# A change to a kernel

A Trainium2 kernel in Tile. Each change is traced through the code before it is run; then its result is given, and at the end why.

## The inputs

From the reference program:

~~~python
D_MODEL = 1024
BATCH = 1
SEQ = 512
DEPTH = 2
CTX_LEN = 256
GRID_W = 64
EPS = 1e-6
ROPE_BASE = 10000.0
ROT_DIM = 64
Q_BLOCK = 128
DA_HEADS = 4
DA_HEAD_DIM = ROT_DIM
DA_V_DIM = 2 * DA_HEAD_DIM
DA_QK_COLS = DA_HEADS * 2 * DA_HEAD_DIM
DA_WIDTH = DA_HEADS * DA_V_DIM
SSD_HEADS = 8
SSD_HEAD_DIM = 64
SSD_INNER = SSD_HEADS * SSD_HEAD_DIM
SSD_GROUPS = 2
SSD_STATE = 128
SSD_CONV = 5
SSD_CHUNK = 128
SSD_XBC = SSD_INNER + 2 * SSD_GROUPS * SSD_STATE
MLA_HEADS = 4
MLA_Q_LORA = 384
MLA_KV_LORA = 256
MLA_NOPE = 128
MLA_ROPE = ROT_DIM
MLA_V = 128
MLA_WIDTH = MLA_HEADS * MLA_V
HY_WIDTH = 512
HY_ORDER = 2
HY_SHORT = 3
HY_EMB = 33
HY_HIDDEN = 64
HY_TARGET = 1e-2
HY_DECAY_SHORT = 0.3
HY_DECAY_LONG = 1.5
N_BRANCH = 4
COLS_DA = 2 * DA_QK_COLS + DA_WIDTH
COLS_SSD = SSD_INNER + SSD_XBC + 2 * SSD_HEADS
COLS_MLA = MLA_Q_LORA + MLA_KV_LORA + MLA_ROPE
COLS_HY = (HY_ORDER + 1) * HY_WIDTH
COLS_GATE = N_BRANCH * D_MODEL
~~~

The reference program's inputs, by name, type and shape:

~~~text
x: float32 [1, 512, 1024]
c: float32 [1, 1024]
ctx: float32 [1, 256, 1024]
c_ctx: float32 [1024]
mod_w: float32 [2, 1024, 6144]
mod_b: float32 [2, 6144]
norm_mix_pre: float32 [2, 1024]
norm_mix_post: float32 [2, 1024]
norm_ffn_pre: float32 [2, 1024]
norm_ffn_post: float32 [2, 1024]
w_in: float32 [2, 1024, 9424]
da_lambda: float32 [2, 4, 64]
da_subln: float32 [2, 128]
ssd_conv_w: float32 [2, 5, 1024]
ssd_conv_b: float32 [2, 1024]
ssd_a_log: float32 [2, 2, 8]
ssd_dt_bias: float32 [2, 2, 8]
ssd_d: float32 [2, 8]
ssd_norm: float32 [2, 512]
mla_q_norm: float32 [2, 384]
mla_w_uq: float32 [2, 384, 768]
mla_kv_norm: float32 [2, 256]
mla_w_ukv: float32 [2, 256, 1024]
hy_conv_w: float32 [2, 3, 1536]
hy_conv_b: float32 [2, 1536]
hy_w1: float32 [2, 33, 64]
hy_b1: float32 [2, 64]
hy_freq1: float32 [2, 64]
hy_w2: float32 [2, 64, 64]
hy_b2: float32 [2, 64]
hy_freq2: float32 [2, 64]
hy_w3: float32 [2, 64, 2048]
hy_bias: float32 [2, 2, 512]
w_br_da: float32 [2, 512, 1024]
w_br_ssd: float32 [2, 512, 1024]
w_br_mla: float32 [2, 512, 1024]
w_br_hy: float32 [2, 512, 1024]
w_out: float32 [2, 1024, 1024]
ffn_w1: float32 [2, 1024, 2816]
ffn_w3: float32 [2, 1024, 2816]
ffn_w2: float32 [2, 2816, 1024]
~~~

## The kernel

This version passes the check below. Parts that the changes do not touch are left out, as marked.

~~~python
import bisect
import heapq
import math
from contextlib import ExitStack
import numpy as np
import concourse.bacc as bacc
import concourse.bass as bass
import concourse.tile as tile
from concourse import mybir
F32 = mybir.dt.float32
F32R = mybir.dt.float32r
I32 = mybir.dt.int32
# ... lines 13 to 15 left out
PSUM = bass.MemoryType.PSUM
DRAM = bass.MemoryType.DRAM
D = 1024
NLAT = 512
NCTX = 256
T = NLAT + NCTX
NTB = T // 128
# ... lines 23 to 39 left out
CTX = (NLAT, T)
# ... lines 41 to 46 left out
class Plan:
    LAT = {"V": 128.0, "S": 135.0, "G": 100.0, "T": 197.0, "D": 0.0}
    LAT_PE = {"V": 240.0, "S": 190.0, "G": 200.0, "T": 0.0, "D": 0.0}
# ... lines 50 to 52 left out
    BIAS = {"V": 1.7, "S": 1.0, "G": 1.0, "T": 1.0, "D": 1.0}
# ... lines 54 to 56 left out
    WARM_FROM = 600.0
    WARM_PART = 0.7
    class Engine:
        def __init__(self, plan, name):
            self.plan, self.name = plan, name
        def __getattr__(self, method):
            return lambda *args, **kw: self.plan.record([(e, method, args, kw) for e in self.name])
# ... lines 64 to 73 left out
    def pool(self, name, bufs=1, **kw):
        self.pools[name] = kw
        dry = self.tc.tile_pool(name=name, bufs=bufs, **kw).__enter__()
        return Plan.Pool(self, dry, name, bufs)
    class Pool:
        def __init__(self, plan, dry, name, bufs):
            self.plan, self.dry, self.name, self.bufs = plan, dry, name, bufs
        def tile(self, shape, dtype, tag=None, name=None, bufs=None):
            kw = dict(tag=tag) if tag else {}
            t = self.dry.tile(shape, dtype, name=name, bufs=bufs or self.bufs, **kw)
            self.plan.tiles[t.name] = self.name, list(shape), dtype, name
# ... lines 85 to 89 left out
    def region(ap):
        dims = list(ap.ap)
        if ap.space == DRAM:
            lo = hi = ap.offset
            for st, n in dims:
                lo, hi = lo + min(0, st * (n - 1)), hi + max(0, st * (n - 1))
            return 0, 1, lo, hi + 1
        ps, np_ = dims[0]
        p0, f = divmod(ap.offset, ps) if ps else (0, ap.offset)
        lo = hi = f
        for st, n in dims[1:]:
# ... lines 101 to 106 left out
    def cols(ap):
        n = 1
        for _, c in list(ap.ap)[1:]:
            n *= c
        return n
    def cost(self, eng, method, writes, reads, kw):
        n = self.cols(writes[0])
        if method == "dma_start":
            c = 4
            for _, k in list(writes[0].ap):
                c *= k
            return (1050.0 if eng == "G" else 60.0), c
        wide = [self.cols(r) for r in reads]
        if eng == "T":
            load = 0.836 * self.cols(kw.get("lhsT", reads[0]))
            if "tile_position" in kw:
                return 0.5 * n, 0
            if reads[0].dtype != F32:
                return max(0.417 * n + 2.5, load), 0
            return max(0.834 * n + 2, load) * (1 if method == "transpose" else 2), 0
        if eng == "V":
            n = max([n] + wide)
            if method == "reciprocal":
                return 69 + 6.25 * n, 0
            fast = method in ("tensor_scalar", "tensor_copy") and all(r.space != PSUM for r in reads)
            return 69 + n * (0.52 if fast else 1.042) + (60 if n > 4 and min(wide, default=n) == 1 else 0), 0
        if eng == "S":
            scalars = sum(isinstance(kw.get(k), bass.AP) for k in ("scale", "bias", "accum_out"))
            return (51 if reads[0].space == PSUM else 94) + 0.834 * n + 93 * scalars, 0
        if method == "tensor_scalar":
            return 260 + 3.33 * n, 0
        return 60 + n * (2.3 if len(reads) > 1 else 1.2), 0
    def record(self, calls):
        eng, method, args, kw = calls[0]
        key = (args[0].name, args[0].offset if method == "matmul" and "tile_position" not in kw else -1) if eng == "T" else None
        acc, costs = [], {}
        for eng, method, args, kw in calls:
            writes = [args[0]] + ([kw["accum_out"]] if "accum_out" in kw else [])
            reads = [v for v in list(args[1:]) + [v for k, v in kw.items() if k != "accum_out"] if isinstance(v, bass.AP)]
            costs[eng], move = self.cost(eng, method, writes, reads, kw)
            acc += [(False, r.name) + self.region(r) for r in reads] + [(True, w.name) + self.region(w) for w in writes]
        pr = set()
        for w, name, p0, p1, f0, f1 in acc:
            for e in self.hist.get(name, ()):
# ... lines 151 to 164 left out
        for w, name, p0, p1, f0, f1 in acc:
            op[3][name] = True
            keep = [e for e in self.hist.get(name, ()) if not (w and p0 <= e[1] and e[2] <= p1 and f0 <= e[3] and e[4] <= f1)]
# ... lines 168 to 171 left out
    def schedule(self):
        for o in self.ops:
            o[3] = [t for t in o[3] if t in self.tag]
        seq, best = list(range(len(self.ops))), None
        for k, seed in enumerate(self.PASSES):
            time, order, slot, gap = self.one_pass(seq, k % 2 == 1, seed)
            if k % 2 == 0 and (best is None or time < best[0]):
                best = time, order, slot, gap
            seq = [i for i, _ in order][::-1]
        self.time, self.order, self.slot, self.gap = best
    def one_pass(self, seq, back, seed):
# ... lines 183 to 199 left out
        for i, o in enumerate(ops):
            for t in o[3]:
                first.setdefault(t, i)
                last[t] = i
                users[t] = users.get(t, 0) + 1
# ... lines 205 to 209 left out
        slots = {g: list(range(c))[::-1] for g, c in self.cap.items()}
# ... lines 211 to 220 left out
        freed, gap = {}, {}
        cand, dirty = {}, set("VSGTD")
        def fits(i):
# ... lines 224 to 227 left out
            for t in new:
                g = self.tag[t]
                k, f = want.get(g, (0, 0))
# ... lines 231 to 240 left out
        def wake(g, t=None):
            seen = set() if slots[g] else set("VSGTD")
            for r in list(parked[g]):
# ... lines 244 to 251 left out
                    dirty.update(ops[i][0])
        def eta(e, i):
            t = max(free[e], now, ready[i])
            for r in avail[e]:
                if r >= rank[i]:
                    break
                j = at[r]
                if ready[j] <= t and len(ops[j][0]) == 1:
                    t += ops[j][0][e]
            return t + ops[i][0][e] * self.BIAS[e]
        def better(e, i):
            t = max(free[e], now, ready[i]) + ops[i][0][e] * self.BIAS[e]
            return any(eta(o, i) < t for o in ops[i][0] if o != e)
        while len(order) < n:
            for e in [e for e in "VSGTD" if e in dirty]:
                best = None
                t0 = max(free[e], now)
                for r in list(avail[e]):
                    i = at[r]
                    s = max(ready[i], t0, lanes[-self.LANES] if e == "D" else 0.0)
                    if (best is None or s < best[0]) and fits(i) and not (len(ops[i][0]) > 1 and better(e, i)):
                        best = (s, r)
                        if s <= t0:
                            break
                cand[e] = best and best + (e,)
            best = min((c for c in cand.values() if c is not None), default=None)
            if events and (best is None or events[0][0] <= best[0]):
                t, tile_ = heapq.heappop(events)
                now = max(now, t)
                g = self.tag[tile_]
                slots[g].append(slot[tile_])
                freed[g, slot[tile_]] = t
                if last[tile_] >= front:
                    occ[g][front:last[tile_] + 1] -= 1
                dirty = set("VSGTD")
                wake(g)
                continue
            s, r, eng = best
            i = at[r]
            costs, move, _, tiles = ops[i]
            now = max(now, s)
            for e in costs:
                avail[e].remove(r)
            idle, free[eng] = free[eng], s + costs[eng]
            end = free[eng]
            if move:
                dma = max(dma, end + 0.5 * self.DMA_LAT) + move / self.DMA_RATE
                end = dma + 0.5 * self.DMA_LAT
                lanes.append(end)
            order.append((seq[i], eng))
            done[i] = 1
            dirty = {"V", "S", "G"} if eng in "VSG" else {eng}
            for t in tiles:
                g = self.tag[t]
                if t not in slot:
                    slot[t] = slots[g].pop()
                    idle = max(idle, freed.get((g, slot[t]), 0.0))
                    occ[g][front:first[t]] += 1
                    dirty = set("VSGTD")
                    wake(g, t)
                users[t] -= 1
                if not users[t]:
                    heapq.heappush(events, (end + self.LAT[eng], t))
            if eng == "T" and s > idle:
                gap[seq[i]] = s - idle
            for j in succ[i]:
                need[j] -= 1
                ready[j] = max(ready[j], end + (self.LAT_PE if "T" in ops[j][0] else self.LAT)[eng])
                if not need[j]:
                    for e in ops[j][0]:
                        bisect.insort(avail[e], rank[j])
                        dirty.add(e)
            if i == front:
                while front < n and done[front]:
                    front += 1
                dirty = set("VSGTD")
                if front < n:
                    for t in ops[front][3]:
                        wake(self.tag[t])
        return max(free.values()), order, slot, gap
# ... lines 332 to 347 stand in the diff
        real = {}
        def tensor(name, dtype):
            if (name, dtype) not in real:
                p, shape, dt, nm = self.tiles[name]
                if name not in real:
                    kw = dict(tag=f"{self.tag[name][1]}{self.slot[name]}") if name in self.tag else {}
                    real[name] = pools[p].tile(shape, dt, name=nm, **kw)
                real[name, dtype] = real[name].bitcast(dtype).tensor
            return real[name, dtype]
        def place(v):
            if isinstance(v, bass.AP) and v.name in self.tiles:
                return bass.AP(tensor(v.name, v.dtype), v.offset, v.ap)
            return v
        with ExitStack() as ctx:
            pools = {n: ctx.enter_context(tc.tile_pool(name=n, bufs=1, **kw)) for n, kw in self.pools.items()}
            for name, (_, _, dtype, _) in self.tiles.items():
                if name not in self.tag:
                    tensor(name, dtype)
            with tc.manual_schedule():
                for i, e in self.order:
                    if e == "T" and self.gap.get(i, 0.0) > self.WARM_FROM:
                        self.warm_up(i, tensor, engines[e])
                    for c in self.ops[i][2]:
                        _, method, args, kw = c[e]
                        getattr(engines[e], method)(*map(place, args), **{k: place(v) for k, v in kw.items()})
def trace(plan: Plan, a: dict, out: bass.AP, dbg=None, depth=2):
    V, S, G, PE, SP = (plan.engines[e] for e in "VSGTD")
    const = plan.pool("const")
    pers = plan.pool("pers")
    wpool = plan.pool("wpool", 3)
    pU = plan.pool("pU", 39)
    pW = plan.pool("pW", 19)
    sm = plan.pool("sm", 2)
    psS = plan.pool("psS", 2, space=PSUM)
    psA = plan.pool("psA", 4, space=PSUM)
    dram = plan.pool("dram", space=DRAM)
    def size(shape):
        n = 1
        for d in shape[1:]:
            n *= d
        return n
    def tU(name, shape=(128, T), dt=F32):
        assert size(shape) <= 768, shape
        return pU.tile(list(shape), dt, tag="U", name=name)
    def tW(name, shape=(128, 512), dt=F32):
        assert size(shape) <= 512, shape
        return pW.tile(list(shape), dt, tag="W", name=name)
    def t1(name, shape=(128, 256), dt=F32):
        assert size(shape) <= 256, shape
        return sm.tile(list(shape), dt, tag="s1", name=name, bufs=6)
    def tS(name="pS"):
        return psS.tile([128, 1024], F32, tag="S", name=name)
    def tA(name="pA"):
        return psA.tile([128, 512], F32, tag="A", name=name)
    def tB(name, segs):
        return [(s0, s1, tA(name)) for s0, s1 in segs]
    def blocks(tbs):
        tbs = list(tbs)
        return [tbs[i:i + 4] for i in range(0, len(tbs), 4)]
    def f32(ap):
        return ap.bitcast(F32)
    def r32(ap):
        return ap.bitcast(F32R)
    def show(name, ap, sl=None):
        if dbg is not None and name in dbg:
            SP.dma_start(dbg[name] if sl is None else dbg[name][sl], ap)
    def run(steps):
        for s in steps:
            s()
    def weave(main, side, mode=0):
        if not main or not side or mode:
            run(side + main if mode == 1 else main + side)
            return
        main, side = list(main), list(side)
        done = 0
        for i, m in enumerate(main):
            m()
            upto = (i + 1) * len(side) // len(main)
            while done < upto:
                side[done]()
                done += 1
        run(side[done:])
    def zip_steps(x, y):
        out_ = []
        for i in range(max(len(x), len(y))):
            out_ += list(x[i:i + 1]) + list(y[i:i + 1])
        return out_
    def stagger(items, lag=1, order=None):
        items = list(items)
        steps = []
        depth_ = max(len(i) for i in items)
        for t in range(len(items) + (depth_ - 1) * lag):
            for k in order or range(depth_):
                i = t - k * lag
                if 0 <= i < len(items) and k < len(items[i]):
                    steps.append(items[i][k])
        return steps
    cst = const.tile([128, 5, 128], F32, name="cst")
    SP.dma_start(cst, a["cst"])
    ident, tri_f, tri_b, msk_f, msk_b = (cst[:, i, :] for i in range(5))
    plan.warm = const.tile([128, 128], F32R, name="warm")
    V.tensor_copy(plan.warm, ident)
    ones = const.tile([128, 128], F32, name="ones")
    G.memset(ones, 1.0)
    rope_cell = {}
    ccol = const.tile([128, 8, 2], F32, name="ccol")
    SP.dma_start(ccol, a["ccol"])
    csil = const.tile([128, 46], F32, name="csil")
# ... lines 456 to 460 left out
    hwt = const.tile([128, 4], F32, name="hwt")
# ... lines 462 to 470 left out
    d_gt = dram.tile([4, 8, 128, T], F32, name="d_gt")
    d_mix = dram.tile([8, 128, T], F32, name="d_mix")
# ... lines 473 to 491 left out
        for _ in range(3):
# ... lines 493 to 539 left out
    def mod_chunk(l, j, tags=("raw",), fine=False):
# ... lines 541 to 543 left out
        def rows(k):
            def go():
# ... lines 546 to 550 left out
                for g in range(4):
                    PE.matmul(cell["ps"][32 * g:32 * g + 32, :256], lhsT=csil[:, 2 * k:2 * k + 32], rhs=w[:, g], start=(k == 0), stop=(k == 7),
                              tile_position=(0, 32 * g))
# ... lines 554 to 575 left out
        steps = [rows(k) for k in range(8)]
# ... lines 577 to 1235 left out
    def attn_items(score, tr, pv, pv2, need_ctx):
        items = []
        for qb in range(NTB if need_ctx else NLB):
            keys, chunks = ((0, T), list(range(NTB))) if qb < NLB else (CTX, [4, 5])
# ... lines 1240 to 1591 left out
    for l in range(depth):
# ... lines 1593 to 1596 left out
        tbs = list(range(NTB)) if need_ctx else list(range(NLB))
# ... lines 1598 to 1608 left out
        def fill(place):
            steps = []
            for x in FILL[l].get(place, ()):
# ... lines 1612 to 1928 left out
def tile_hybrid_backbone(tc: tile.TileContext, a: dict, out: bass.AP, dbg=None, depth=2):
# ... lines 1930 to 1939 left out
def _shape_constants():
# ... lines 1941 to 1945 left out
    k["cst"] = np.ascontiguousarray(np.stack(
        [np.eye(128, dtype=np.float32), le, ge, (1 - le) * neg, (1 - ge) * neg], axis=1)).astype(np.float32)
    t = np.arange(NLAT)
    inv = (np.float32(10000.0) ** (-np.arange(16, dtype=np.float32) / np.float32(16))).astype(np.float32)
# ... lines 1950 to 1952 left out
    k["rope"] = np.ascontiguousarray(np.stack([cc.T, ss.T], axis=1)).astype(np.float32)
# ... lines 1954 to 1956 left out
    for nm, n in (("L", NLAT), ("C", NCTX)):
        r = np.arange(128)
        if nm == "L":
# ... lines 1960 to 1966 left out
            tb += [[q.T] for q in quad]
            tb += [[odd[c][kt][cs].T for kt in range(2) for c in range(2)] for cs in range(2)]
            order = np.concatenate([np.arange(q, n, 4) for q in (0, 2, 1, 3)])
        else:
# ... lines 1971 to 1973 left out
            tb = [[x] for x in tb + [tb[0].T, tb[1].T]]
# ... lines 1975 to 1980 left out
        tf = np.arange(n, dtype=np.float32)
        tu = (tf / np.float32(n - 1)).astype(np.float32)
        bf = np.linspace(1e-4, 15, 16, dtype=np.float32)
# ... lines 1984 to 1986 left out
        k["feat" + nm] = np.ascontiguousarray(feats[order].T)
        deltas = np.abs(np.linspace(math.log(1e-2) / 1.5, math.log(1e-2) / 0.3, 512, dtype=np.float32))
# ... lines 1989 to 2006 left out
def kernel(**inputs):
# ... lines 2008 to 2010 left out
    aps = {n: nc.dram_tensor(f"in_{n}", v.shape, mybir.dt.from_np(v.dtype), kind="ExternalInput").ap()
# ... lines 2012 to 2017 left out
~~~

## The check

Each version is built for the chip and then run in the instruction-level simulator with its race detector on. The run must end, and the outputs must be finite and agree with the reference within bounds. A version can fail by a data race, a semaphore race, a deadlock, NaN or inf, wrong values, a read of memory that it has not written, or a refusal by the build. The simulator fills memory that was never written with NaN and refuses most reads of bytes that still belong to an earlier tile. Tile gives a tile its slot at its first write; tiles of one tag take their slots in the order in which the code first writes them, while other ready work may be reordered; a deadlock over slots is found when the kernel is built. The race detector takes semaphore waits and drains, with what follows from them, as order. Queue order serves between TensorE's matmuls and transposes, except in the row-tile case below; on another engine it does not order a compute instruction's write after an earlier compute instruction's read, whatever the distance. It also counts as data races, when nothing orders them, two engines on one PSUM bank and 32-partition quadrant, reads included; two matmuls from different row tiles of one tiling mode into one bank and quadrant; and two Pool instructions in which different Q7 cores both read or both write the same 16 partitions, the cores being counted from each operand's start partition. A wait on an engine's compute instruction covers its earlier compute instructions. Most reads of SBUF or PSUM bytes last written under another tensor's name are refused, padding included.

## Change 1, to the kernel above

~~~diff
--- before.py
+++ after.py
@@ -332,16 +332,19 @@
     def warm_up(self, i, tensor, engine):
         _, method, args, kw = self.ops[i][2][0]["T"]
         v = args[0]
-        dims = list(v.ap)
-        cols = dims[-1][1]
-        if method != "matmul" or "tile_position" in kw or not kw["start"] or dims[0][1] != 128 or len(dims) != 2 or cols % 128:
+        (step, rows), *dims = list(v.ap)
+        cols = self.cols(v)
+        if "tile_position" in kw or not kw.get("start", True) or dims[-1][0] != 1 or dims[-1][1] % 128:
             return
-        w, n = self.warm, cols // 128
+        w = self.warm
         const = tensor(w.name, w.dtype)
-        moving = bass.AP(const, w.offset, [list(w.ap)[0], [0, n], [1, 128]])
-        out = bass.AP(tensor(v.name, v.dtype), v.offset, [dims[0], [128, n], [1, 128]])
-        for _ in range(int(self.WARM_PART * self.gap[i] / (cols / 2.4 + 13.3))):
-            engine.matmul(out, lhsT=bass.AP(const, w.offset, w.ap), rhs=moving, start=True, stop=True)
+        if dims[-1][1] > 128:
+            dims[-1:] = [(128, dims[-1][1] // 128), (1, 128)]
+        moving = bass.AP(const, w.offset, [list(w.ap)[0]] + [[0, n] for _, n in dims[:-1]] + [[1, 128]])
+        out = bass.AP(tensor(v.name, v.dtype), v.offset, [[step, rows]] + [list(d) for d in dims])
+        weights = bass.AP(const, w.offset, [list(w.ap)[0], [1, rows]])
+        for _ in range(int(self.WARM_PART * self.gap[i] / (max(cols / 2.4, 107.0) + 13.3))):
+            engine.matmul(out, lhsT=weights, rhs=moving, start=True, stop=True)
     def issue(self, tc):
         nc = tc.nc
         engines = {"V": nc.vector, "S": nc.scalar, "G": nc.gpsimd, "T": nc.tensor, "D": nc.sync}
~~~

### Trace

1. The single hunk rewrites `warm_up`, which issues dummy matmuls on TensorE into the PSUM output `v` of the TensorE op that follows a gap above `WARM_FROM`.
- The test `method != "matmul"` is removed, and `kw["start"]` becomes `kw.get("start", True)`.
- The tests `dims[0][1] != 128` and `len(dims) != 2` are removed; `dims[-1][0] != 1` is added.
- `cols` becomes `self.cols(v)`, the product of all free dims.
- An innermost run above 128 is split into `(128, n), (1, 128)`.
- `moving` reads `warm` with step 0 on every outer dim; `out` keeps `v.dtype` and `v.offset`; `weights` is `warm` cut to `rows` columns.
- The repeat count divides by `max(cols / 2.4, 107.0) + 13.3`.
- Touched: SBUF tile `warm` ([128, 128] F32R), PSUM tags "S" (2 slots of 2 banks) and "A" (4 slots of 1 bank). No semaphore, pool or tag is added.

2. Does the old case still produce the same instruction? Take `v` = [128, 512], `start=True`. `dims` = [(1, 512)] becomes [(128, 4), (1, 128)]. `moving` = [part, [0, 4], [1, 128]], `out` = [[step, 128], [128, 4], [1, 128]], `weights` = [part, [1, 128]], all as before. For `cols` = 128 no split happens, and `moving` = [part, [1, 128]] gives 128 columns against 128 output columns. The shapes agree.

3. Repeat counts. With gap 601 and `cols` = 512: 0.7·601 = 420.7, over 213.3 + 13.3 = 226.6, gives 1. With `cols` = 128: 420.7 / 120.3 gives 3, where the old code gave 420.7 / 66.6 = 6. With gap 3000 and `cols` = 256: 2100 / 120.3 gives 17. Only the number of overwrites moves.

4. Are the reads of `warm` written and in bounds? `V.tensor_copy(plan.warm, ident)` fills all 128 × 128 elements under the name `warm`, and `warm` sits in `const` with no tag. `weights` reads columns 0 to `rows`−1 with `rows` ≤ 128; `moving` reads columns 0 to 127. Both lie inside that copy.

5. Matmuls with fewer than 128 rows, now admitted. For `v` = [64, 512], `weights` is [128, 64], `moving` has 512 columns, and the product is [64, 512], equal to `out`. The contraction stays at 128 partitions from partition 0, so the dummy uses the full row range. The real matmul follows with `start=True` on the same AP. The Trainium skill, "PSUM — Partial Sum Buffer", states that a first matmul clears the written-bits of its bank on the quadrants it writes and overwrites its own elements, and that matmuls complete in program order. The dummy identity values are therefore replaced by the real op.

6. Does the dummy clear bits of a group that is still open? For a real matmul with `start=True`, the dummy starts at the same address and partition. That page records one case, 70 rows under float32r, where partitions 0-95 were cleared, which is the same rounding to written quadrants as for other dtypes. The dummy clears what the real op clears directly afterwards, so nothing extra is lost. One residue: float32r forces the full column group by that page, and an `out` with `rows` < 128 starting above partition 0 may not be accepted in that mode. The matmul calls that would show such an output are left out.

7. Multi-dim outputs. `v` = [128, 2, 128] with outer step 256 gives `moving` = [part, [0, 2], [1, 128]] and an `out` equal to `v`. `v` = [128, 2, 256] gives four dims on both sides, 512 columns, the same elements as `v`. The footprint never exceeds that of the real op, so it stays in one bank wherever the real op does.

8. Transposes, now admitted. `cost` has a branch `method == "transpose"` and `record` tests `method == "matmul"`, so transposes are recorded on "T". A transpose has no `start` keyword, `kw.get("start", True)` gives True, and an output with a 128-wide unit-step run passes the filter. `attn_items(score, tr, pv, pv2, need_ctx)` names a `tr` stage, and the first transpose into a tile is likely to wait on another engine, so gaps above 600 are probable there.

9. Do values survive at a transpose? The dummy writes only the transpose's own elements. It clears the bank's bits, so the transpose overwrites there whether or not it carries the first flag. Neighbouring 128-column blocks written by earlier transposes keep their data, since only bits are cleared. An open accumulation group in the same bank would be hurt only if the transpose itself did not clear bits; packing transposes with the first flag is the documented idiom, and the builder's flag for `transpose` is not among the printed lines.

10. Is the output dtype legal at a transpose? `out` uses `tensor(v.name, v.dtype)`. The same PSUM page gives fp32 as the matmul output on trn2, while transposes write the input dtype uncast. The printed dtypes are F32, F32R and I32, all 4 bytes, and `tA` and `tS` are F32 tiles. In `cost`, the factor `(1 if method == "transpose" else 2)` lies after the return for `reads[0].dtype != F32`, so it serves transposes with F32 input, hence F32 output. For these the dummy is F32R × F32R into F32, the legal form. A transpose of F32R data would carry an F32R output view into a plain matmul; the Trainium skill does not say whether that is refused, and the transpose calls are left out.

11. Ordering against other engines. The dummy is traced through `engine.matmul` inside the real `tc` under `tc.manual_schedule()`, with its AP on the placed tile, so Tile records its write like any other. It becomes the first writer of the slot, or a writer beside earlier blocks, and takes the waits on the slot's earlier readers that the real op needed; its bank and quadrants equal the real op's. No wait is removed by the hunk.

12. Row tiles. Ops with `tile_position`, such as `tile_position=(0, 32 * g)`, still return early. The dummy's operands start at partition 0 with 128 rows, so it has no second row tile in its own tiling mode to collide with. A real op at row offset 64 with K = 64 belongs to another mode.

13. Deadlock over slots? The dummy sits directly in front of the real op on the same queue and needs only `warm` and that op's output tile. The order of first writes per tag is unchanged.

14. Weighing. No fault follows from the printed lines. Possible ones, in order of meeting: a build refusal of a float32r matmul with a partial-row, offset or F32R-typed output (steps 6, 10), then lost accumulation bits beside a transpose (step 9). Both depend on lines left out. The riskiest new access is the dummy write into a transpose's output, closed by `out = bass.AP(tensor(v.name, v.dtype), v.offset, ...)`, which confines it to elements the real op overwrites next. The version should pass.

Verdict before the run: it passes the check (chance of passing: 62 in 100).

### Result

The version read memory that it had not written, or went out of bounds.

~~~text
RuntimeError: Attempt to read data for sbuf tensor warm_82 (id: 7) accessed memory that's uninitialized
~~~

## Trying a fix

The message says that an instruction read SBUF tensor `warm_82` where nothing had been written. `warm` has one printed writer, `V.tensor_copy(plan.warm, ident)`, which fills all 128 columns, and `weights` and `moving` stay inside them, so order is the fault, not range. Step 4 checked only the range. `issue` walks `self.order`, and `warm_up` reads `warm` there, outside `record`, so the scheduler knows no edge from the copy to any dummy and may place the copy behind a TensorE op with a large gap. The widened filter, which dropped `method != "matmul"` and the 128-row and two-dim tests, likely admits such an early op, perhaps a transpose. Its dummy is then traced before the copy. A repair must keep dummies behind the copy; `issue` is the one place that knows the final order.

~~~diff
--- before.py
+++ after.py
@@ -368,10 +368,12 @@
                     tensor(name, dtype)
             with tc.manual_schedule():
+                filled = False
                 for i, e in self.order:
-                    if e == "T" and self.gap.get(i, 0.0) > self.WARM_FROM:
+                    if filled and e == "T" and self.gap.get(i, 0.0) > self.WARM_FROM:
                         self.warm_up(i, tensor, engines[e])
                     for c in self.ops[i][2]:
                         _, method, args, kw = c[e]
                         getattr(engines[e], method)(*map(place, args), **{k: place(v) for k, v in kw.items()})
+                        filled = filled or args[0].name == self.warm.name
 def trace(plan: Plan, a: dict, out: bass.AP, dbg=None, depth=2):
     V, S, G, PE, SP = (plan.engines[e] for e in "VSGTD")
~~~

Every dummy is now traced after the copy into `warm`, so Tile gives it the wait on that write; the copy never waits on a dummy behind it, so no cycle arises. Dummies ahead of the copy are dropped, and the wider filter stays for the rest. No tile or slot is added. The remaining risk is a fault that the first one hid: a dummy beside an open accumulation group at a transpose, or an ordering fault on partial rows. Chance of passing: 82 in 100.

The patched version passed the check.

The run confirms that keeping dummies behind the copy removes the refused read; it does not name the op that drew the early dummy, and the patched version was not run on a chip. The patch cures the fault and gives up the warm-ups ahead of the copy. The try's "`issue` is the one place that knows the final order" is false: `schedule` sets `self.order` before `issue` walks it.

## Why change 1 failed

The rule comes from the check: a plain matmul's read of bytes not yet written is refused. Tile orders a read after a write only when the write is traced first, and the dummies are traced outside `record`. The unordered read also stands in the passing kernel. Only the narrow filter protected it: every op it admitted with a large enough gap evidently came after the copy.

On a chip (not run), where the real op carries the first flag, likely only the checker objects: the stale product lands on the real op's own elements, and the Trainium skill, "PSUM — Partial Sum Buffer", states that a first matmul overwrites them. An fp32 transpose without that flag could add to the stale product instead.

The trace in hindsight. Step 4 asked whether `warm` was written and closed on coverage: "Both lie inside that copy." It assumed that the copy is issued before every dummy. Step 8 found that new ops pass the filter but never asked how early one stands. Step 11 checked only the dummy's write, and step 13 noted that it needs `warm` without testing that. Step 14 is false in naming the dummy write as the riskiest new access and in finding no fault in the printed lines: the read of `warm` was the fault, and the missing order is visible there.

Step 9 is false in "so the transpose overwrites there whether or not it carries the first flag": the dummy clears the bank's bits, then sets them on the elements it writes, so an fp32 transpose without the flag could add. The patched version keeps this code; its pass shows only that no such addition spoiled the outputs in the simulator. The refusals feared in steps 6 and 10 did not occur. The counts in step 3 (1, 3, 6, 17) hold.

To carry over. When instructions are injected at issue time outside the scheduler's recorded dependencies, and a change widens where they are injected, check that the writer of each tile they read is issued before the earliest injection point now admitted. A write that stands earlier in the source is not thereby earlier in the scheduled order.
